# A change to a kernel

A Trainium2 kernel in raw Bass. Each change is traced through the code before it is run; then its result is given, and at the end why.

## The inputs

From the reference program:

~~~python
D_MODEL = 1024
BATCH = 1
SEQ = 512
DEPTH = 2
F32 = jnp.float32
GRID_W = 64
CTX_LEN = 256
N_EVEN = (DEPTH + 1) // 2
N_ODD = DEPTH // 2
DEEPNORM_ALPHA = (2.0 * DEPTH) ** 0.25
DEEPNORM_BETA = (8.0 * DEPTH) ** -0.25
N_MOD = 6
EPS = 1e-6
GDN_HEADS = 4
GDN_DK = 128
GDN_DV = 128
GDN_CONV = 5
GDN_CHUNK = 64
MLA_HEADS = 4
MLA_Q_LORA = 256
MLA_KV_LORA = 256
MLA_NOPE = 128
MLA_ROPE = 64
MLA_DV = 128
Q_BLOCK = 128
ROPE_THETA = 10000.0
NA_HEADS = 8
NA_DH = 64
NA_KH = 8
NA_KW = 16
HG_HEADS = 4
HG_DK = 128
HG_DV = 128
HG_CHUNK = 64
N_EXPERTS = 16
EXPERT_FF = 1024
EC_CAPACITY = 2
GDN_QKV = GDN_HEADS * (2 * GDN_DK + GDN_DV)
EVEN_SPLITS = (GDN_QKV, GDN_HEADS * GDN_DV, 4 * GDN_HEADS, MLA_Q_LORA, MLA_KV_LORA, MLA_ROPE)
EVEN_IN = GDN_QKV + GDN_HEADS * GDN_DV + 4 * GDN_HEADS + MLA_Q_LORA + MLA_KV_LORA + MLA_ROPE
EVEN_MIX = GDN_HEADS * GDN_DV + MLA_HEADS * MLA_DV
NA_QKV = 3 * NA_HEADS * NA_DH
ODD_MIX = NA_HEADS * NA_DH + HG_HEADS * HG_DV
~~~

The reference program's inputs, by name, type and shape:

~~~text
x: float32 [1, 512, 1024]
c: float32 [1, 1024]
ctx: float32 [1, 256, 1024]
c_ctx: float32 [1024]
w_mod: float32 [2, 1024, 6144]
b_mod: float32 [2, 6144]
ln_g: float32 [2, 2, 1024]
ln_b: float32 [2, 2, 1024]
even_w_in: float32 [1, 1024, 2640]
gdn_conv: float32 [1, 5, 1536]
gdn_a_log: float32 [1, 2, 4]
gdn_dt_bias: float32 [1, 2, 4]
gdn_norm: float32 [1, 128]
mla_q_norm: float32 [1, 256]
mla_kv_norm: float32 [1, 256]
mla_w_uq: float32 [1, 256, 768]
mla_w_ukv: float32 [1, 256, 1024]
even_w_out: float32 [1, 1024, 1024]
odd_w_in: float32 [1, 1024, 4096]
na_rpb: float32 [1, 8, 15, 31]
hg_lb: float32 [1, 2, 512]
hg_norm: float32 [1, 128]
odd_w_out: float32 [1, 1024, 1024]
moe_router: float32 [2, 1024, 16]
moe_w_gate: float32 [2, 16, 1024, 1024]
moe_w_up: float32 [2, 16, 1024, 1024]
moe_w_down: float32 [2, 16, 1024, 1024]
~~~

## The kernel

This version passes the check below. Parts that the changes do not touch are left out, as marked.

~~~python
import math
from contextlib import ExitStack
import numpy as np
import concourse.bass as bass
from concourse import mybir
F32 = mybir.dt.float32
I32 = mybir.dt.int32
ALU = mybir.AluOpType
ACT = mybir.ActivationFunctionType
AX = mybir.AxisListType
P = 128
D = 1024
KB = D // P
S_LAT, S_CTX = 512, 256
TOK = S_LAT + S_CTX
NT = TOK // P
CT = S_CTX // P
LT = S_LAT // P
H = 4
HW = H * P
DEPTH = 2
NMOD = 6
EPS = 1e-6
ALPHA = (2.0 * DEPTH) ** 0.25
TAPS = 5
ROPE = 64
GRID = 64
ROWS = S_LAT // GRID
NA_H, NA_D = 8, 64
NA_KH, NA_KW = 8, 16
NE = 16
FF = 1024
CAP_L = 2 * S_LAT // NE
CAP_C = 2 * S_CTX // NE
NEG = -1e30
LEVELS = 7
CW = 256
# ... lines 38 to 42 left out
MOD_PAD = 32
MLA_SCALE = (P + ROPE) ** -0.5
NA_SCALE = NA_D ** -0.5
# ... lines 46 to 78 left out
    where, cols, at = {}, [], 0
# ... lines 80 to 85 left out
CONST, CONST_AT = shape_constants()
RESIDENT = CONST_AT["rope_cos"][0]
def program(nc, t, upto=None, dumps=()):
    es = ExitStack()
    with es:
# ... lines 91 to 93 left out
        def sem(name):
            sem_count[0] += 1
            return es.enter_context(nc.semaphore(name))
        ring = sb("ring", RING * KB * CW)
        X = sb("X", NT * D)[:, :].rearrange("p (t d) -> p t d", t=NT)
        cst = sb("cst", RESIDENT)
# ... lines 100 to 102 left out
        bank = [es.enter_context(nc.psum_tensor(f"bank{i}", [P, 512], F32)) for i in range(8)]
        def C(name):
            a, b = CONST_AT[name]
            return cst[:, a:b]
# ... lines 107 to 133 left out
        ident, ones = C("ident"), C("ones")
        MC = SM(DEPTH, NMOD * KB, 2)
        BMC = SM(DEPTH, NMOD * KB)
        CC = SM(KB, 2)
        CPAD = SM(KB, MOD_PAD)
        COLS = SM(64)
        GQ, GKV = COLS[:, 0:2], COLS[:, 2:4]
        ALOG, DTB = COLS[:, 8:16], COLS[:, 16:24]
        LB, OML, LBX = COLS[:, 24:32], COLS[:, 32:40], COLS[:, 40:48]
        CONVW = SM(12, TAPS)
        ROUT = SM(DEPTH, KB * 32)
        GN = SM(DEPTH, P)
# ... lines 146 to 150 left out
        dve_step = sem("dve_step")
        act_step = sem("act_step")
        pool_step = sem("pool_step")
        loaded = sem("loaded")
# ... lines 155 to 162 left out
            def settle(self):
                if self.n:
                    self.e.wait_ge(self.s, self.n)
            def then(self, ins):
                self(ins)
                self.settle()
        dv, ac, po = Chain(dve_step, nc.vector), Chain(act_step, nc.scalar), Chain(pool_step, nc.gpsimd)
# ... lines 170 to 172 left out
        released = {}
        n_chunks = [0]
        def chunk(src, k, n):
            chunks.append((n_chunks[0], src, k, n))
            n_chunks[0] += 1
            return n_chunks[0] - 1
        def slot(idx, k=KB, n=CW):
            s = idx % RING
            return ring[:, s * KB * CW:s * KB * CW + k * n].rearrange("p (k n) -> p k n", k=k)
# ... lines 182 to 185 left out
        def wait_chunk(pe, idx):
            pe.wait_ge(w_full[idx % RING], loads_until(idx))
        phases, chunks_until = [], []
        def phase(name, pe=None, act=None, dve=None, pool=None):
            phases.append((name, pe, act, dve, pool))
            chunks_until.append(n_chunks[0])
        calls = {}
        def base(name, n):
# ... lines 194 to 252 stand in the diff
                self.l, self.third = l, third
                self.rows, self.cols = bank[banks[0]], bank[banks[1]]
# ... lines 255 to 264 left out
            def pe_rows(self, ks):
                for k in ks:
                    wait_chunk(nc.tensor, self.idxs[k])
                    w = slot(self.idxs[k], 1, MOD_COLS)
                    for g in range(4):
                        mm = nc.tensor.matmul(self.rows[g * MOD_PAD:(g + 1) * MOD_PAD, :], CPAD[:, k, :],
                                              w[:, 0, g * 512:(g + 1) * 512], start=k == 0, stop=k == KB - 1)
                    mm.then_inc(mod_rows, 1)
# ... lines 273 to 277 left out
            def act(self):
                nc.scalar.wait_ge(mod_rows, self.b + KB)
                nc.scalar.activation(self.copy, self.rows[:, :], ACT.Copy).then_inc(mod_copy, 1)
            def dve(self):
# ... lines 282 to 286 left out
                bias = BMC[:, l, c0:c0 + n].rearrange("p (g f a) -> p g f a", g=4, a=1).to_broadcast([P, 4, 4, 2])
                dv.then(nc.vector.tensor_tensor(dst, src, bias, ALU.add))
                for part in (1, 4):
                    if part // 2 == self.third:
                        v = MC[:, l, part * KB:(part + 1) * KB, :]
# ... lines 292 to 333 stand in the diff
                released[idx] = (pj_full, b + i + 1)
            def pe():
                for i, (idx, products, evacuate) in enumerate(jobs):
                    if i == 0 or jobs[i - 1][0] != idx:
# ... lines 338 to 346 stand in the diff
                    if act_after and i in act_after:
                        nc.scalar.wait_ge(pj_dve, bd + i // 2)
# ... lines 349 to 354 stand in the diff
            phase(name, pe=pe, act=act, dve=dve, pool=pool)
        def evac(dst, rows=slice(0, P)):
            def go(eng, bk):
                src = bk[rows, 0:int(np.prod(dst.shape[1:]))]
                if eng is nc.scalar:
                    return nc.scalar.activation(dst, src, ACT.Copy)
                return nc.vector.tensor_copy(dst, src)
            go.dst = dst
            return go
# ... lines 364 to 371 left out
        def feature_jobs(idx, lhs, rhs, kb, cols, dst, silu=False):
            jobs = []
            for a, b_ in cols:
                def products(bk, a=a, b_=b_):
                    for k in range(kb):
                        mm = nc.tensor.matmul(bk[:, 0:b_ - a], lhs(k), rhs(k, a, b_), start=k == 0, stop=k == kb - 1)
                    return mm
                jobs.append((idx, products, evac(dst(a, b_))))
            return jobs
        ALL = [(0, 384), (384, TOK)]
        LAT = [(S_CTX, TOK)]
        def weights_to_features(src, width, dst, cols, at0=0):
# ... lines 384 to 392 left out
        def weights_to_tokens(src, width, dst, tiles, tokens=None):
# ... lines 394 to 399 left out
                    def products(bk, idx=idx, tl=tl, n=c1 - c0):
                        for k in range(KB):
                            lhs = tokens(tl, k) if tokens else UT[:, k, tl * P:(tl + 1) * P]
                            mm = nc.tensor.matmul(bk[:, 0:n], lhs, slot(idx, KB, n)[:, k, :], start=k == 0, stop=k == KB - 1)
                        return mm
                    jobs.append((idx, products, evac(dst(tl, c0, c1))))
            return jobs
        P34 = A(6144, 4, TOK)
        KR = A(9216, TOK)
        QN = A(9984, H, TOK)
        QR = A(13056, 2, TOK)
# ... lines 411 to 413 left out
        ROW = [A(23808, TOK), A(24576, TOK), A(6144, TOK), A(6912, TOK)]
# ... lines 415 to 467 stand in the diff
            iq = chunk(t["mla_w_uq"], 2, H * QKW)
            ik = chunk(t["mla_w_ukv"], 2, H * 2 * P)
            wq, wk = slot(iq, 2, H * QKW), slot(ik, 2, H * 2 * P)
            for h in range(H):
                jobs += feature_jobs(iq, lambda k, h=h: wq[:, k, h * QKW:h * QKW + P], lambda k, a, b_: P34[:, k, a:b_], 2,
                                     ALL, lambda a, b_, h=h: QN[:, h, a:b_])
            for j in range(2):
                for a, b_ in ALL:
                    def products(bk, j=j, a=a, b_=b_):
                        for s in range(2):
                            w0 = (2 * j + s) * QKW + P
                            for k in range(2):
                                mm = nc.tensor.matmul(bk[s * ROPE:(s + 1) * ROPE, 0:b_ - a], wq[:, k, w0:w0 + ROPE],
# ... lines 481 to 489 stand in the diff
                        mm = nc.tensor.matmul(bk[:, :], P34[:, 2 + k, tl * P:(tl + 1) * P],
                                              wk[:, k, :].rearrange("p (h c) -> p h c", h=H)[:, :, P:2 * P],
# ... lines 492 to 522 stand in the diff
            np_ = len(pairs)
            b = base("at", 2 * np_)
# ... lines 525 to 628 left out
                def out(p):
                    nc.vector.wait_ge(at_o, bp + p + 1)
                    dst, src = pairs[p]["dst"]
                    nc.vector.tensor_copy(dst, src(bank[7])).then_inc(at_oc, 1)
# ... lines 633 to 749 left out
        nm_sq, nm_sum, nm_rs, nm_bc, nm_out = (sem(f"nm_{x}") for x in ("sq", "sum", "rs", "bc", "out"))
        dc_g = sem("dc_g")
        cum = {x: sem(f"cum_{x}") for x in ("rows", "sums", "cols", "col_copy", "last", "last_copy", "sum_exps")}
# ... lines 753 to 762 left out
        ab_rows, ab_copy, ab_cols = (sem(f"ab_{x}") for x in ("rows", "copy", "cols"))
# ... lines 764 to 883 left out
                def square(i):
                    x, h = blocks[i]
                    if i >= 4:
                        nc.scalar.wait_ge(nm_sum, 1)
                    nc.scalar.activation(SQ[i % 4], x[:, h, :], ACT.Square).then_inc(nm_sq, 1)
# ... lines 889 to 1346 left out
        gt_sq, gt_rs, gt_ready, gt_full, gt_done = (sem(f"gt_{x}") for x in ("sq", "rs", "ready", "full", "done"))
# ... lines 1348 to 1357 left out
        def gated_norm(l, O, Z, SQ, MIX, tiles, mod=None, fetch=None):
# ... lines 1359 to 1428 left out
        NQ, NK, NV = A(6144, H, S_LAT), A(8192, H, TOK), A(11264, NT, HW)
# ... lines 1430 to 1581 left out
                def out(p):
                    hp, i = pairs[p]
                    nc.vector.wait_ge(at_o, bp + p + 1)
                    nc.vector.tensor_copy(MIXN[:, hp, :].rearrange("p (r w) -> p r w", r=ROWS)[:, :, 16 * i:16 * (i + 1)], bank[6 + p % 2][:, 0:P].rearrange("p (r w) -> p r w", r=ROWS)).then_inc(at_oc, 1)
# ... lines 1586 to 1599 left out
        HQ, ZT = A(6144, H, S_LAT), A(16384, 2, H * TOK)
# ... lines 1601 to 1665 left out
            def products(n, d, j):
                if j == 0:
                    return decays(n, d)
                n_j = P >> j
                at = H * (P - 2 * n_j)
                return FB[n % 2][d].rearrange("p h c -> p (h c)")[:, at:at + H * n_j].rearrange("p (h c) -> p h c", h=H)
# ... lines 1672 to 1703 left out
                def turn(n, d):
                    nc.tensor.wait_ge(hg["fin"], per_tile(n, d))
                    if n:
                        nc.tensor.wait_ge(hg["done"], per_tile(n - 1, d))
                    for h in range(H):
                        mm = nc.tensor.transpose(heads(bk(d, 3)[:, :])[:, h, :], KS[n % 2][d][:, h, :], ident)
                    mm.then_inc(hg["turn"], 1)
# ... lines 1711 to 1782 left out
                nc.scalar.wait_ge(hg["turn"], per_tile(n, d))
# ... lines 1784 to 1958 left out
                def turn(p):
                    if p:
                        nc.tensor.wait_ge(tn_done, bp + p)
                    elif spreads:
                        nc.tensor.wait_ge(bc_done, calls["bcd"])
                    turn_pair(tiles[2 * p], bl + 2 * p, turns, bp + p)
# ... lines 1965 to 2017 left out
        XGL, XGC = A(8192, D), A(9216, D)
# ... lines 2019 to 2079 left out
            def act():
                nc.scalar.wait_ge(rt["log"], o + 1)
                nc.scalar.activation(LGS[:, S_CTX:TOK], bank[0][:, :], ACT.Copy).then_inc(rt["copy"], 1)
                nc.scalar.wait_ge(rt["max"], o + 1)
                nc.scalar.activation(aff, aff, ACT.Exp).then_inc(rt["exp"], 1)
# ... lines 2085 to 2128 left out
        ex = {x: sem(f"ex_{x}") for x in ("gather", "xe", "glat", "gate", "up", "silu", "hid", "turn", "ht", "down", "dl", "ds", "dc",
                                          "dt", "scatter", "added", "ptcur", "xg", "gates", "rows_lat", "rows_ctx", "res")}
# ... lines 2131 to 2134 left out
        def expert_loop(l, with_ctx):
# ... lines 2136 to 2153 left out
            G_, U_, C_, D_, DC_, T_, GA_, SC_ = bank
# ... lines 2155 to 2160 left out
            bl_stored = base("stored_tiles", len(tiles)) + len(tiles)
            YL = A(17408, NT, D) if with_ctx else X
# ... lines 2163 to 2169 stand in the diff
                       ptcur=0 if with_ctx else 1, xg=32 if with_ctx else 16)
            per["res"] = 0
            credit = dict(res=len(tiles), xe=1, silu=1, hid=1, ht=1, dl=1, dc=1 if with_ctx else 0, added=0 if with_ctx else 1)
# ... lines 2173 to 2175 left out
            def at(x, i, n):
                return start[x] + n + i * per[x]
# ... lines 2178 to 2272 left out
            def half(hf):
# ... lines 2274 to 2293 stand in the diff
                    if n == 0:
# ... lines 2295 to 2297 left out
                        nc.tensor.wait_ge(ex["ptcur"], at("ptcur", i, per["ptcur"]))
# ... lines 2299 to 2308 left out
                            nc.tensor.wait_ge(ex["silu"], at("silu", i, nh * e + 1))
# ... lines 2310 to 2320 left out
                            nc.tensor.wait_ge(ex["hid"], at("hid", i, nh * e + 1))
# ... lines 2322 to 2330 left out
                def gate_up_both(i, e):
                    xl, xc = XE[:, :, e * M:e * M + CAP_L], XE[:, :, e * M + CAP_L:(e + 1) * M]
                    for jj in (0, 2):
# ... lines 2334 to 2337 left out
                                nc.tensor.wait_ge(ex["silu"], at("silu", i, nh * e + 1))
# ... lines 2339 to 2346 left out
                                nc.tensor.wait_ge(ex["hid"], at("hid", i, nh * e + 1))
# ... lines 2348 to 2351 left out
                        for j in (jj, jj + 1):
                            for kk in range(2):
# ... lines 2354 to 2356 left out
                                if kk == 1:
                                    mm.then_inc(ex["gate"], 1)
                                for hf in range(2):
                                    mm = nc.tensor.matmul(C_[quarter(2 + hf), :], xc[:, k, :], wu[j](kk, hf), start=k == 0, stop=k == KB - 1)
                            mm.then_inc(ex["up"], 1)
                def down_both(i, e, gathers):
                    nc.tensor.wait_ge(ex["ht"], at("ht", i, nh * e + 1 + 1))
                    nc.tensor.wait_ge(ex["dl"], at("dl", i, e + 1))
                    for jj in (0, 2):
                        w = {}
                        for j in (jj, jj + 1):
# ... lines 2368 to 2375 stand in the diff
                            nc.tensor.wait_ge(ex["ht"], at("ht", i, nh * e + 2 + 1))
                            nc.tensor.wait_ge(ex["dc"], at("dc", i, e + 1))
                        for j in (jj, jj + 1):
                            for kk in range(2):
                                f = 2 * j + kk
                                for hf in range(2):
# ... lines 2382 to 2388 stand in the diff
                        if with_ctx and b_ == 3:
                            nc.tensor.wait_ge(ex["hid"], at("hid", i, nh * e + 2 + 1))
# ... lines 2391 to 2396 stand in the diff
                        mm.then_inc(ex["turn"], 1)
                def down(i, e, steps, gathers, at0):
                    nc.tensor.wait_ge(ex["ht"], at("ht", i, nh * e + 1 + 1))
                    nc.tensor.wait_ge(ex["dl"], at("dl", i, e + 1))
                    for j in range(4):
                        c = at0 + j
# ... lines 2403 to 2410 stand in the diff
                        mm.then_inc(ex["down"], 1)
# ... lines 2412 to 2414 left out
                def skewed_pair(i, first_pair, last_pair):
                    nc.tensor.wait_ge(ex["xe"], at("xe", i, KB + 1))
                    gate_up_both(i, 0)
                    if not first_pair:
                        down_both(i - 1, 1, False)
# ... lines 2420 to 2426 stand in the diff
                    nc.tensor.wait_ge(ex["xe"], at("xe", i, KB + 1))
                    for e in range(2):
                        steps, gathers = e == 0 and not first_pair, e == 1 and not last_pair
# ... lines 2430 to 2432 left out
                        if gathers:
                            gather(i + 1, 0)
# ... lines 2435 to 2445 stand in the diff
                else:
# ... lines 2447 to 2513 left out
            def dve():
                for x in ("xe", "hid", "dl", "dc", "added"):
# ... lines 2516 to 2528 stand in the diff
                    tl, hf = outs[n]
                    nc.vector.wait_ge(ex["scatter"], at("scatter", i, n + 1))
                    y = YACC[:, tl, hf * 512:(hf + 1) * 512]
                    nc.vector.tensor_tensor(y, y, SC_[:, :], ALU.add).then_inc(ex["added"], 1)
# ... lines 2533 to 2569 left out
                        nc.vector.tensor_tensor(HID, SIL, U_[:, :], ALU.mult).then_inc(ex["hid"], 1)
                        if with_ctx:
                            nc.vector.wait_ge(ex["silu"], at("silu", i, nh * e + 2 + 1))
                            nc.vector.tensor_tensor(HIDC[64:P, :], SILC[64:P, :], C_[64:P, :], ALU.mult).then_inc(ex["hid"], 1)
# ... lines 2574 to 2600 left out
                for n, tl in enumerate(tiles):
# ... lines 2602 to 2610 left out
                    elif not with_ctx:
                        nc.vector.wait_ge(loaded, n_loads)
# ... lines 2613 to 2617 left out
                    nc.vector.wait_ge(ln_done, bl + len(tiles))
# ... lines 2619 to 2625 stand in the diff
                                                 bass.IndirectOffsetOnAxis(ap=CURI[:, 0:1], axis=0)).then_inc(ex["xg"], 16)
                    if with_ctx:
                        nc.gpsimd.indirect_dma_start(XGC[0:2 * CAP_C, :], None, TOK_CTX,
                                                     bass.IndirectOffsetOnAxis(ap=CURI[0:2 * CAP_C, 1:2], axis=0)).then_inc(ex["xg"], 16)
# ... lines 2630 to 2685 left out
                        scatter_rows(i)
# ... lines 2687 to 2698 stand in the diff
        gdn_scan()
# ... lines 2700 to 2703 left out
        gated_norm(0, OG, SZ, A(15360, NT, HW), MIX0, list(range(NT)), mod=(1, 1, (5, 6), 27720), fetch=fetch_mla)
# ... lines 2705 to 2712 left out
        gated_norm(1, OH, SG, A(2048, LT, HW), MIXH, list(range(LT)), mod=(1, 2, (5, 6), 17408))
# ... lines 2714 to 2811 left out
~~~

## The check

Each version is built for the chip and then run in the instruction-level simulator with its race detector on. The run must end, and the outputs must be finite and agree with the reference within bounds. A version can fail by a data race, a semaphore race, a deadlock, NaN or inf, wrong values, a read of memory that it has not written, or a refusal by the build. The simulator fills memory that was never written with NaN and refuses most reads of bytes that still belong to an earlier tile.

## Change 1, to the kernel above

~~~diff
--- before.py
+++ after.py
@@ -194,59 +194,66 @@
             b = calls.get(name, 0)
             calls[name] = b + n
             return b
+        def load(dst, src):
+            nc.scalar.dma_start(dst, src).then_inc(loaded, 16)
         def start(mod):
-            n_load = [0]
+            UT = A(0, KB, TOK)
+            EARLY = 3
+            def turn_latent(k):
+                for i in range(LT):
+                    mm = nc.tensor.transpose(bank[k % 4][:, i * P:(i + 1) * P], X[:, CT + i, k * P:(k + 1) * P], ident)
+                mm.then_inc(tr_full_l, 1)
+            def turn_context(k):
+                for i in range(CT):
+                    mm = nc.tensor.transpose(bank[4 + k % 4][:, i * P:(i + 1) * P], X[:, i, k * P:(k + 1) * P], ident)
+                mm.then_inc(tr_full_c, 1)
             def pe():
                 nc.tensor.wait_ge(silu_c, 1)
-                mod.pe_rows(range(KB))
+                mod.pe_rows(range(KB - 1))
+                nc.tensor.wait_ge(loaded, early_loads)
+                for k in range(EARLY):
+                    turn_latent(k)
+                    turn_context(k)
+                mod.pe_rows(range(KB - 1, KB))
                 mod.pe_turn()
+                nc.tensor.wait_ge(mod_added, 1)
+                for k in range(EARLY, KB):
+                    if k >= 4:
+                        nc.tensor.wait_ge(tr_done_l, k - 3)
+                    turn_latent(k)
+                    if k >= 4:
+                        nc.tensor.wait_ge(tr_done_c, k - 3)
+                    turn_context(k)
             def act():
-                def load(dst, src):
-                    nc.scalar.dma_start(dst, src).then_inc(loaded, 16)
-                    n_load[0] += 16
                 ia, ib = CONST_AT["ident"]
                 for dst, src in ((CC, t["cc"].rearrange("p (k n) -> p k n", k=KB)),
                                  (BMC, t["b_mod_cols"].rearrange("p (l n) -> p l n", l=DEPTH)),
                                  (cst[:, ia:ib], t["consts"][:, ia:ib])):
                     nc.scalar.dma_start(dst, src).then_inc(first_loaded, 16)
+                nc.scalar.wait_ge(first_loaded, 48)
+                nc.scalar.wait_ge(pad_zero, 1)
+                nc.scalar.activation(CPAD[:, :, 0:2], CC, ACT.Silu).then_inc(silu_c, 1)
                 load(X[:, 0:CT, :], t["ctx"].rearrange("o (t p) d -> p (o t) d", p=P))
                 load(X[:, CT:NT, :], t["x"].rearrange("o (t p) d -> p (o t) d", p=P))
-                load(COLS[:, 0:2], t["q_gain_cols"])
-                load(COLS[:, 2:4], t["kv_gain_cols"])
-                load(ALOG, t["gdn_a_log"].rearrange("o a b -> o (a b)").to_broadcast([P, 8]))
-                load(DTB, t["gdn_dt_bias"].rearrange("o a b -> o (a b)").to_broadcast([P, 8]))
-                load(LBX, t["hg_lb_cols"])
-                load(CONVW, t["conv_cols"].rearrange("p (k n) -> p k n", k=12))
-                nc.scalar.wait_ge(pad_zero, 1)
-                for l in range(DEPTH):
-                    load(ROUT[:, l, :].rearrange("p (k n) -> p k n", k=KB)[:, :, 0:NE],
-                         t["moe_router"][l].rearrange("(k p) n -> p k n", p=P))
-                load(GN[:, 0, :], t["gdn_norm"].to_broadcast([P, P]))
-                load(GN[:, 1, :], t["hg_norm"].to_broadcast([P, P]))
-                nc.scalar.dma_start(cst[:, ib:RESIDENT], t["consts"][:, ib:RESIDENT]).then_inc(consts_loaded, 16)
-                nc.scalar.wait_ge(first_loaded, 48)
-                nc.scalar.activation(CPAD[:, :, 0:2], CC, ACT.Silu).then_inc(silu_c, 1)
                 mod.act()
-                nc.scalar.wait_ge(loaded, n_load[0])
-                nc.scalar.activation(ALOG, ALOG, ACT.Exp)
-                nc.scalar.wait_ge(lb_sub, 1)
-                nc.scalar.activation(LB, LB, ACT.Exp).then_inc(lb_exp, 1)
+                nc.scalar.wait_ge(mod_added, 1)
+                for k in range(KB):
+                    nc.scalar.wait_ge(tr_full_l, k + 1)
+                    nc.scalar.activation(UT[:, k, S_CTX:TOK], bank[k % 4][:, :], ACT.Identity,
+                                         bias=MC[:, 0, k, 0:1], scale=MC[:, 0, KB + k, 0:1]).then_inc(tr_done_l, 1)
             def dve():
+                nc.vector.memset(CPAD, 0.0)
                 nc.vector.memset(ROUT, 0.0)
-                nc.vector.memset(CPAD, 0.0)
                 nc.vector.drain().then_inc(pad_zero, 1)
-                nc.vector.wait_ge(loaded, total_loads_at_start)
-                nc.vector.tensor_tensor(LB, LBX, LBX, ALU.subtract).then_inc(lb_sub, 1)
-                nc.vector.wait_ge(lb_exp, 1)
-                dv.then(nc.vector.reciprocal(OML, LB))
-                dv.then(nc.vector.tensor_tensor(LB, LB, OML, ALU.mult))
-                dv.then(nc.vector.tensor_tensor(LB, LB, LB, ALU.subtract))
-                dv.then(nc.vector.tensor_scalar(OML, LB, -1.0, 1.0, ALU.mult, ALU.add))
                 mod.dve()
+                for k in range(KB):
+                    nc.vector.wait_ge(tr_full_c, k + 1)
+                    nc.vector.tensor_scalar(UT[:, k, 0:S_CTX], bank[4 + k % 4][:, 0:S_CTX],
+                                            MC[:, 0, KB + k, 1:2], MC[:, 0, k, 1:2], ALU.mult, ALU.add).then_inc(tr_done_c, 1)
             phase("mod0", pe=pe, act=act, dve=dve)
         silu_c, lb_sub, lb_exp, pad_zero = sem("silu_c"), sem("lb_sub"), sem("lb_exp"), sem("pad_zero")
         first_loaded, consts_loaded = sem("first_loaded"), sem("consts_loaded")
-        total_loads_at_start = 16 * 12
+        early_loads, total_loads_at_start = 16 * 2, 16 * 12
         mod_rows, mod_copy, mod_cols, mod_added = (sem(f"mod_{x}") for x in ("rows", "copy", "cols", "added"))
         class Modulation:
             def __init__(self, l, third, banks, at, at_once=True):
@@ -292,42 +299,8 @@
                         dv.then(nc.vector.tensor_scalar(v, v, 1.0, None, ALU.add))
                 nc.vector.drain().then_inc(mod_added, 1)
         tr_full_l, tr_full_c, tr_done_l, tr_done_c = (sem(f"tr_{x}") for x in ("full_l", "full_c", "done_l", "done_c"))
-        def modulated_transpose(l, part_scale, part_shift, with_ctx=True):
-            UT = A(0, KB, TOK)
-            b = base("tr", KB)
-            bc = base("trc", KB) if with_ctx else 0
-            def pe():
-                for k in range(KB):
-                    if k >= 4:
-                        nc.tensor.wait_ge(tr_done_l, b + k - 3)
-                    for i in range(LT):
-                        mm = nc.tensor.transpose(bank[k % 4][:, i * P:(i + 1) * P],
-                                                 X[:, CT + i, k * P:(k + 1) * P], ident)
-                    mm.then_inc(tr_full_l, 1)
-                    if with_ctx:
-                        if k >= 4:
-                            nc.tensor.wait_ge(tr_done_c, bc + k - 3)
-                        for i in range(CT):
-                            mm = nc.tensor.transpose(bank[4 + k % 4][:, i * P:(i + 1) * P],
-                                                     X[:, i, k * P:(k + 1) * P], ident)
-                        mm.then_inc(tr_full_c, 1)
-            def act():
-                for k in range(KB):
-                    nc.scalar.wait_ge(tr_full_l, b + k + 1)
-                    nc.scalar.activation(UT[:, k, S_CTX:TOK], bank[k % 4][:, :], ACT.Identity,
-                                         bias=MC[:, l, part_shift * KB + k, 0:1],
-                                         scale=MC[:, l, part_scale * KB + k, 0:1]).then_inc(tr_done_l, 1)
-            def dve():
-                if with_ctx:
-                    for k in range(KB):
-                        nc.vector.wait_ge(tr_full_c, bc + k + 1)
-                        nc.vector.tensor_scalar(UT[:, k, 0:S_CTX], bank[4 + k % 4][:, 0:S_CTX],
-                                                MC[:, l, part_scale * KB + k, 1:2],
-                                                MC[:, l, part_shift * KB + k, 1:2],
-                                                ALU.mult, ALU.add).then_inc(tr_done_c, 1)
-            phase(f"ut{l}_{part_scale}", pe=pe, act=act, dve=dve)
         pj_full, pj_act, pj_dve = sem("pj_full"), sem("pj_act"), sem("pj_dve")
-        def project(name, jobs, pool=None, act_after=None):
+        def project(name, jobs, pool=None, act_after=None, before={}):
             b = base("pj", len(jobs))
             ba, bd = base("pja", (len(jobs) + 1) // 2), base("pjd", len(jobs) // 2)
             for i, (idx, _, _) in enumerate(jobs):
@@ -338,9 +311,13 @@
                         wait_chunk(nc.tensor, idx)
                     if i >= 8:
                         nc.tensor.wait_ge((pj_act, pj_dve)[i % 2], (ba, bd)[i % 2] + (i - 8) // 2 + 1)
+                    if ("pe", i) in before:
+                        before["pe", i](ba, bd)
                     last = products(bank[i % 8])
                     last.then_inc(pj_full, 1)
             def act():
+                if ("act", 0) in before:
+                    before["act", 0]()
                 for i in range(0, len(jobs), 2):
                     nc.scalar.wait_ge(pj_full, b + i + 1)
                     jobs[i][2](nc.scalar, bank[i % 8]).then_inc(pj_act, 1)
@@ -349,6 +326,8 @@
                         nc.scalar.wait_ge(pj_act, ba + i // 2)
                         act_after[i]()
             def dve():
+                if ("dve", 0) in before:
+                    before["dve", 0]()
                 for i in range(1, len(jobs), 2):
                     nc.vector.wait_ge(pj_full, b + i + 1)
                     jobs[i][2](nc.vector, bank[i % 8]).then_inc(pj_dve, 1)
@@ -415,53 +394,113 @@
         PT = A(25344, 2 * NT, P)
         ROPE_T = A(26880, 1152)
         R_COS, R_SIN, R_SWAP = ROPE_T[:, 0:512], ROPE_T[:, 512:1024], ROPE_T[:, 1024:1152]
+        bias_in, bias_made, banded = [sem(f"bias_in{i}") for i in range(2)], sem("bias_made"), sem("banded")
+        ms_sq, ms_sum, ms_rs, ms_out = (sem(f"ms_{x}") for x in ("sq", "sum", "rs", "out"))
+        lnc_loaded = sem("lnc_loaded")
+        LNR = A(28560, P)[0:4 * KB * DEPTH, :]
+        RN = A(14592, 2, TOK)
         def mla_latents():
             w = t["even_w_in"]
             at = 3 * HW + HW + 16
             UT = A(0, KB, TOK)
-            jobs = weights_to_features(w[:, at:at + 2 * CW], 2 * CW, lambda f, a, b: P34[:, f, a:b], ALL)
-            idx = chunk(w[:, at + 2 * CW:at + 2 * CW + ROPE], KB, ROPE)
-            for a, b_ in ALL:
-                def products(bk, a=a, b_=b_):
+            SQ = [A(23808, 2, TOK), A(25344, 2, TOK)]
+            i_f = [chunk(w[:, at + j * CW:at + (j + 1) * CW], KB, CW) for j in range(2)]
+            i_r = chunk(w[:, at + 2 * CW:at + 2 * CW + ROPE], KB, ROPE)
+            latents = [(f, a, b_) for f in range(4) for a, b_ in ALL]
+            n = len(latents)
+            b, ba, bd = base("pj", n + 2), base("pja", n // 2), base("pjd", n // 2 + 2)
+            for j in range(2):
+                released[i_f[j]] = (pj_full, b + 4 * j + 4)
+            released[i_r] = (pj_full, b + n + 2)
+            def pe():
+                def rotary(i, a, b_):
                     for k in range(KB):
                         for rows in (slice(0, ROPE), slice(ROPE, P)):
-                            mm = nc.tensor.matmul(bk[rows, 0:b_ - a], slot(idx, KB, ROPE)[:, k, :], UT[:, k, a:b_],
+                            mm = nc.tensor.matmul(bank[i][rows, 0:b_ - a], slot(i_r, KB, ROPE)[:, k, :], UT[:, k, a:b_],
                                                   start=k == 0, stop=k == KB - 1)
-                    return mm
-                jobs.append((idx, products, evac(KR[:, a:b_])))
-            project("mla_latents", jobs)
-        bias_in, bias_made, banded = [sem(f"bias_in{i}") for i in range(2)], sem("bias_made"), sem("banded")
-        ms_sq, ms_sum, ms_rs, ms_out = (sem(f"ms_{x}") for x in ("sq", "sum", "rs", "out"))
-        def mla_norm():
-            SQ, RN = A(23808, 2, TOK), A(25344, TOK)
+                    mm.then_inc(pj_full, 1)
+                def square_sums(g):
+                    nc.tensor.wait_ge(ms_sq, g + 1)
+                    for i, (a, b_) in enumerate(ALL):
+                        for k in range(2):
+                            mm = nc.tensor.matmul(bank[2 * g + 2 + i][:, 0:b_ - a], ones, SQ[g][:, k, a:b_], start=k == 0, stop=k == 1)
+                        mm.then_inc(ms_sum, 1)
+                for i, (f, a, b_) in enumerate(latents):
+                    if i % 4 == 0:
+                        wait_chunk(nc.tensor, i_f[i // 4])
+                    for k in range(KB):
+                        mm = nc.tensor.matmul(bank[i][:, 0:b_ - a], slot(i_f[f // 2])[:, k, (f % 2) * P:(f % 2 + 1) * P],
+                                              UT[:, k, a:b_], start=k == 0, stop=k == KB - 1)
+                    mm.then_inc(pj_full, 1)
+                wait_chunk(nc.tensor, i_r)
+                nc.tensor.wait_ge(pj_act, ba + 1)
+                rotary(0, *ALL[0])
+                nc.tensor.wait_ge(consts_loaded, 16)
+                nc.tensor.wait_ge(pj_act, ba + n // 2)
+                nc.tensor.wait_ge(pj_dve, bd + n // 2)
+                square_sums(0)
+                square_sums(1)
+                rotary(1, *ALL[1])
             def act():
+                def out(i):
+                    f, a, b_ = latents[i]
+                    nc.scalar.wait_ge(pj_full, b + i + 1)
+                    nc.scalar.activation(P34[:, f, a:b_], bank[i][:, 0:b_ - a], ACT.Copy).then_inc(pj_act, 1)
+                def square(g):
+                    nc.scalar.wait_ge(pj_act, ba + 2 * g + 2)
+                    nc.scalar.wait_ge(pj_dve, bd + 2 * g + 2)
+                    nc.scalar.activation(SQ[g], P34[:, 2 * g:2 * g + 2, :], ACT.Square).then_inc(ms_sq, 1)
+                ib = CONST_AT["ident"][1]
+                nc.scalar.dma_start(cst[:, ib:RESIDENT], t["consts"][:, ib:RESIDENT]).then_inc(consts_loaded, 16)
+                load(ROPE_T, t["consts"][:, RESIDENT:RESIDENT + 1152])
+                load(COLS[:, 0:2], t["q_gain_cols"])
+                load(COLS[:, 2:4], t["kv_gain_cols"])
+                load(ALOG, t["gdn_a_log"].rearrange("o a b -> o (a b)").to_broadcast([P, 8]))
+                load(DTB, t["gdn_dt_bias"].rearrange("o a b -> o (a b)").to_broadcast([P, 8]))
+                load(LBX, t["hg_lb_cols"])
+                load(CONVW, t["conv_cols"].rearrange("p (k n) -> p k n", k=12))
+                for l in range(DEPTH):
+                    load(ROUT[:, l, :].rearrange("p (k n) -> p k n", k=KB)[:, :, 0:NE],
+                         t["moe_router"][l].rearrange("(k p) n -> p k n", p=P))
+                load(GN[:, 0, :], t["gdn_norm"].to_broadcast([P, P]))
+                load(GN[:, 1, :], t["hg_norm"].to_broadcast([P, P]))
+                for l in range(DEPTH):
+                    for i, rows in enumerate((t["ln_g"], t["ln_b"])):
+                        r = 2 * KB * (2 * l + i)
+                        nc.scalar.dma_start(LNR[r:r + 2 * KB, :], rows[l].rearrange("j (k p) -> (j k) p", p=P)).then_inc(lnc_loaded, 16)
+                out(0)
+                out(2)
+                square(0)
+                out(4)
+                out(6)
+                square(1)
                 nc.scalar.wait_ge(consts_loaded, 16)
-                nc.scalar.dma_start(ROPE_T, t["consts"][:, RESIDENT:RESIDENT + 1152]).then_inc(loaded, 16)
                 for g in range(2):
-                    if g:
-                        nc.scalar.wait_ge(ms_sum, 2 * g)
-                    nc.scalar.activation(SQ, P34[:, 2 * g:2 * g + 2, :], ACT.Square).then_inc(ms_sq, 1)
-                    if g:
-                        nc.scalar.wait_ge(ms_out, 2)
-                    for n, (a, b_) in enumerate(ALL):
-                        nc.scalar.wait_ge(ms_sum, 2 * g + n + 1)
-                        ac.then(nc.scalar.activation(RN[:, a:b_], bank[2 * g + n][:, 0:b_ - a], ACT.Ln,
-                                                     bias=C("eps"), scale=1.0 / (2 * P)))
-                        nc.scalar.activation(RN[:, a:b_], RN[:, a:b_], ACT.Exp, scale=-0.5).then_inc(ms_rs, 1)
-            def pe():
+                    for i, (a, b_) in enumerate(ALL):
+                        nc.scalar.wait_ge(ms_sum, 2 * g + i + 1)
+                        ac(nc.scalar.activation(RN[:, g, a:b_], bank[2 * g + 2 + i][:, 0:b_ - a], ACT.Ln,
+                                                bias=C("eps"), scale=1.0 / (2 * P)))
+                ac.settle()
                 for g in range(2):
-                    nc.tensor.wait_ge(ms_sq, g + 1)
-                    for n, (a, b_) in enumerate(ALL):
-                        for k in range(2):
-                            mm = nc.tensor.matmul(bank[2 * g + n][:, 0:b_ - a], ones, SQ[:, k, a:b_], start=k == 0, stop=k == 1)
-                        mm.then_inc(ms_sum, 1)
+                    nc.scalar.activation(RN[:, g, :], RN[:, g, :], ACT.Exp, scale=-0.5).then_inc(ms_rs, 1)
             def dve():
-                for g in range(2):
-                    nc.vector.wait_ge(ms_rs, 2 * g + 2)
-                    for k in range(2):
-                        v = P34[:, 2 * g + k, :]
-                        nc.vector.scalar_tensor_tensor(v, v, (GQ, GKV)[g][:, k:k + 1], RN, ALU.mult, ALU.mult).then_inc(ms_out, 1)
-            phase("mla_norm", pe=pe, act=act, dve=dve)
+                for i in range(1, n, 2):
+                    f, a, b_ = latents[i]
+                    nc.vector.wait_ge(pj_full, b + i + 1)
+                    nc.vector.tensor_copy(P34[:, f, a:b_], bank[i][:, 0:b_ - a]).then_inc(pj_dve, 1)
+                for i, (a, b_) in enumerate(ALL):
+                    if i:
+                        normed_latents(0)
+                    nc.vector.wait_ge(pj_full, b + n + i + 1)
+                    nc.vector.tensor_copy(KR[:, a:b_], bank[i][:, 0:b_ - a]).then_inc(pj_dve, 1)
+            phase("mla_latents", pe=pe, act=act, dve=dve)
+        def normed_latents(g):
+            if not g:
+                nc.vector.wait_ge(loaded, total_loads_at_start + 16)
+            nc.vector.wait_ge(ms_rs, g + 1)
+            for k in range(2):
+                v = P34[:, 2 * g + k, :]
+                nc.vector.scalar_tensor_tensor(v, v, (GQ, GKV)[g][:, k:k + 1], RN[:, g, :], ALU.mult, ALU.mult).then_inc(ms_out, 1)
         def mla_up():
             jobs = []
             QKW = P + ROPE
@@ -481,9 +520,51 @@
                                                       P34[:, k, a:b_], start=k == 0, stop=k == 1)
                         return mm
                     jobs.append((iq, products, evac(QR[:, j, a:b_])))
+            TMP = ROW[0][:, 0:512]
+            n_q = len(jobs)
             for h in range(H):
                 jobs += feature_jobs(ik, lambda k, h=h: wk[:, k, 2 * h * P:2 * h * P + P],
                                      lambda k, a, b_: P34[:, 2 + k, a:b_], 2, ALL, lambda a, b_, h=h: KN[:, h, a:b_])
+            def rotation(x):
+                def products(bk):
+                    return nc.tensor.matmul(bk[:, :], R_SWAP, x, start=True, stop=True)
+                def rotated(eng, bk):
+                    dv(eng.tensor_tensor(TMP, bk[:, :], R_SIN, ALU.mult))
+                    dv.then(eng.tensor_tensor(x, x, R_COS, ALU.mult))
+                    return dv(eng.tensor_tensor(x, x, TMP, ALU.add))
+                return (ik, products, rotated)
+            before = {}
+            for i, x in ((n_q + 1, KR[:, S_CTX:TOK]), (n_q + 5, QR[:, 0, S_CTX:TOK]), (n_q + 9, QR[:, 1, S_CTX:TOK])):
+                jobs.insert(i, rotation(x))
+            def latent_rest_ready(ba, bd):
+                nc.tensor.wait_ge(ms_out, 4)
+            def queries_out(j):
+                def wait(ba, bd):
+                    nc.tensor.wait_ge(pj_act, ba + n_q // 2 - 1 + j)
+                    nc.tensor.wait_ge(pj_dve, bd + n_q // 2 - 1 + j)
+                return wait
+            def first_constants():
+                nc.scalar.wait_ge(loaded, total_loads_at_start + 16)
+                nc.scalar.activation(ALOG, ALOG, ACT.Exp)
+                nc.scalar.wait_ge(lb_sub, 1)
+                nc.scalar.activation(LB, LB, ACT.Exp).then_inc(lb_exp, 1)
+            def lower_bounds():
+                nc.vector.tensor_tensor(LB, LBX, LBX, ALU.subtract).then_inc(lb_sub, 1)
+                normed_latents(1)
+                nc.vector.wait_ge(lb_exp, 1)
+                dv.then(nc.vector.reciprocal(OML, LB))
+                dv.then(nc.vector.tensor_tensor(LB, LB, OML, ALU.mult))
+                dv.then(nc.vector.tensor_tensor(LB, LB, LB, ALU.subtract))
+                dv(nc.vector.tensor_scalar(OML, LB, -1.0, 1.0, ALU.mult, ALU.add))
+            def latents_ready(ba, bd):
+                nc.tensor.wait_ge(ms_out, 2)
+                nc.tensor.wait_ge(loaded, total_loads_at_start + 16)
+            before["pe", 0] = latents_ready
+            before["pe", n_q] = latent_rest_ready
+            before["pe", n_q + 5] = queries_out(0)
+            before["pe", n_q + 9] = queries_out(1)
+            before["act", 0] = first_constants
+            before["dve", 0] = lower_bounds
             for tl in range(NT):
                 def products(bk, tl=tl):
                     for k in range(2):
@@ -492,31 +573,7 @@
                                               start=k == 0, stop=k == 1)
                     return mm
                 jobs.append((ik, products, evac(VM[:, tl, :])))
-            project("mla_up", jobs)
-        rp_full, lnc_loaded = sem("rp_full"), sem("lnc_loaded")
-        LNR = A(28560, P)[0:4 * KB * DEPTH, :]
-        def mla_rope():
-            rows = [QR[:, 0, S_CTX:TOK], QR[:, 1, S_CTX:TOK], KR[:, S_CTX:TOK]]
-            TMP = ROW[0][:, 0:512]
-            def pe():
-                nc.tensor.wait_ge(loaded, rope_loaded)
-                for i, x in enumerate(rows):
-                    nc.tensor.matmul(bank[i][:, :], R_SWAP, x, start=True, stop=True).then_inc(rp_full, 1)
-            def dve():
-                nc.vector.wait_ge(loaded, rope_loaded)
-                for i, x in enumerate(rows):
-                    nc.vector.wait_ge(rp_full, i + 1)
-                    dv.settle()
-                    dv.then(nc.vector.tensor_tensor(TMP, bank[i][:, :], R_SIN, ALU.mult))
-                    dv.then(nc.vector.tensor_tensor(x, x, R_COS, ALU.mult))
-                    dv.then(nc.vector.tensor_tensor(x, x, TMP, ALU.add))
-            def act():
-                for l in range(DEPTH):
-                    for i, w in enumerate((t["ln_g"], t["ln_b"])):
-                        r = 2 * KB * (2 * l + i)
-                        nc.scalar.dma_start(LNR[r:r + 2 * KB, :], w[l].rearrange("j (k p) -> (j k) p", p=P)).then_inc(lnc_loaded, 16)
-            phase("mla_rope", pe=pe, act=act, dve=dve)
-        rope_loaded = total_loads_at_start + 16
+            project("mla_up", jobs, before=before)
         at_s, at_neg, at_exp, at_p, at_t, at_pt, at_o, at_oc = (
             sem(f"at_{x}") for x in ("scores", "negmax", "exp", "probs", "turned", "turned_copy", "out", "out_copy"))
         def attention(name, pairs, row, pt, scale, pool=None):
@@ -2163,7 +2220,7 @@
             bp = base("turned", nt_pairs) if with_ctx else 0
             extra_loads[0] += 2
             n_loads = total_loads_at_start + 16 + 16 * extra_loads[0]
-            per = dict(gather=KB, xe=KB, glat=2 if with_ctx else 0, gate=8, up=8, silu=2 * nh, hid=2 * nh, turn=2 * nh, ht=2 * nh,
+            per = dict(gather=KB // 4, xe=KB, glat=2 if with_ctx else 0, gate=8, up=8, silu=2 * nh, hid=2 * nh, turn=2 * nh, ht=2 * nh,
                        down=8, dl=2, ds=2 if with_ctx else 0, dt=2 if with_ctx else 0, dc=2 if with_ctx else 0,
                        scatter=0 if with_ctx else NS, added=0 if with_ctx else NS,
                        gates=1 if with_ctx else 0, rows_lat=32 if with_ctx else 0, rows_ctx=32 if with_ctx else 0,
@@ -2274,20 +2331,28 @@
                 return slice(hf * CAP_L, (hf + 1) * CAP_L)
             def quarter(q):
                 return slice(q * CAP_C, (q + 1) * CAP_C)
+            def gathered_lat(k):
+                return GA_[:, (k % 4) * 2 * CAP_L:(k % 4 + 1) * 2 * CAP_L]
+            def gathered_ctx(k):
+                return SC_[:, 256 + (k % 4) * 2 * CAP_C:256 + (k % 4 + 1) * 2 * CAP_C]
             if with_ctx:
                 SC_GATE, SC_UP, SC_DOWN = ((), (1,), (3,), (5,)), ((0,), (2,), (4,), (6,)), ((9,), (10,), (11,), ())
             else:
                 SC_GATE, SC_UP, SC_DOWN = ((),) * 4, ((), (0,), (1,), (2,)), ((5,), (6,), (7,), ())
             SC_GAP = (7, 8) if with_ctx else (3, 4)
             def pe():
-                def gather(i, k):
-                    nc.tensor.wait_ge(ex["xe"], at("xe", i, k + 1))
-                    if k == 0:
+                def gather(i, g):
+                    nc.tensor.wait_ge(ex["xe"], at("xe", i, 4 * g + 1))
+                    if g == 0:
                         nc.tensor.wait_ge(ex["xg"], at("xg", i, per["xg"]))
-                    mm = nc.tensor.transpose(GA_[:, 0:2 * CAP_L], XGL[:, k * P:(k + 1) * P], ident)
+                    for k in range(4 * g, 4 * g + 4):
+                        mm = nc.tensor.transpose(gathered_lat(k), XGL[:, k * P:(k + 1) * P], ident)
                     if with_ctx:
-                        mm = nc.tensor.transpose(GA_[:, 2 * CAP_L:2 * M], XGC[0:2 * CAP_C, k * P:(k + 1) * P],
-                                                 ident[0:2 * CAP_C, 0:2 * CAP_C])
+                        if g == 0 and i:
+                            nc.tensor.wait_ge(ex["ht"], at("ht", i - 1, 2 + 1))
+                        for k in range(4 * g, 4 * g + 4):
+                            mm = nc.tensor.transpose(gathered_ctx(k), XGC[0:2 * CAP_C, k * P:(k + 1) * P],
+                                                     ident[0:2 * CAP_C, 0:2 * CAP_C])
                     mm.then_inc(ex["gather"], 1)
                 def scatter(i, n):
                     tl, hf = outs[n]
@@ -2368,8 +2433,8 @@
                             w[j] = held_chunk(2 * i + e, 8 + j)
                             for kk in range(2):
                                 f = 2 * j + kk
-                                if gathers:
-                                    gather(i + 1, f)
+                                if gathers and f % 4 == 0:
+                                    gather(i + 1, f // 4)
                                 for hf in range(2):
                                     nc.tensor.matmul(D_[half(hf), :], HT[:, f % 4, half(f // 4)], w[j](kk, hf), start=f == 0, stop=f == KB - 1)
                         if jj == 0:
@@ -2382,7 +2447,7 @@
                                     mm = nc.tensor.matmul(DC_[quarter(2 * kk + hf), :], HTC[:, f % 4, quarter(f // 4)], w[j](kk, hf),
                                                           start=j == 0, stop=j == 3)
                             mm.then_inc(ex["down"], 1)
-                def turn(i, e):
+                def turn(i, e, gathers=False):
                     nc.tensor.wait_ge(ex["hid"], at("hid", i, nh * e + 1 + 1))
                     nc.tensor.wait_ge(ex["ht"], at("ht", i, nh * e + 1))
                     for b_ in range(4):
@@ -2391,6 +2456,8 @@
                         mm = nc.tensor.transpose(T_[:, b_ * P:(b_ + 1) * P], HID[:, b_ * P:(b_ + 1) * P], ident)
                     mm.then_inc(ex["turn"], 1)
                     if with_ctx:
+                        if gathers:
+                            nc.tensor.wait_ge(ex["xe"], at("xe", i + 1, KB + 1))
                         for b_ in range(4):
                             mm = nc.tensor.transpose(SC_[:, b_ * 2 * CAP_C:(b_ + 1) * 2 * CAP_C],
                                                      HIDC[64:P, b_ * P:(b_ + 1) * P], ident[64:P, 64:P])
@@ -2403,8 +2470,8 @@
                         wait_w(i, c)
                         for kk in range(2):
                             f = 2 * j + kk
-                            if gathers and 1 <= f <= 6:
-                                gather(i + 1, f + 1)
+                            if gathers and f == 4:
+                                gather(i + 1, 1)
                             for hf in range(2):
                                 mm = nc.tensor.matmul(D_[half(hf), :], HT[:, f % 4, half(f // 4)], columns(c, kk, hf),
                                                       start=f == 0, stop=f == KB - 1)
@@ -2420,7 +2487,7 @@
                     turn(i, 0)
                     gate_up_both(i, 1)
                     down_both(i, 0, not last_pair)
-                    turn(i, 1)
+                    turn(i, 1, not last_pair)
                     if last_pair:
                         down_both(i, 1, False)
                 def pair(i, first_pair, last_pair):
@@ -2435,11 +2502,9 @@
                         turn(i, e)
                         if steps:
                             scatter(i - 1, SC_GAP[1])
-                        if gathers:
-                            gather(i + 1, 1)
                         down(i, e, steps, gathers, 12 * e + 8)
-                for k in range(KB):
-                    gather(0, k)
+                for g in range(2):
+                    gather(0, g)
                 if skewed:
                     for i in range(NP):
                         skewed_pair(i, i == 0, i == NP - 1)
@@ -2516,13 +2581,13 @@
                     if credit[x]:
                         nc.vector.sem_inc(ex[x], credit[x])
                 def gathered(i, k):
-                    nc.vector.wait_ge(ex["gather"], at("gather", i, k + 1))
+                    nc.vector.wait_ge(ex["gather"], at("gather", i, k // 4 + 1))
                     xe = XE[:, k, :].rearrange("p (e m) -> p e m", e=2)
                     s, o = 4 * l, 4 * l + 1
-                    ins = nc.vector.tensor_scalar(xe[:, :, 0:CAP_L], GA_[:, 0:2 * CAP_L].rearrange("p (e m) -> p e m", e=2),
+                    ins = nc.vector.tensor_scalar(xe[:, :, 0:CAP_L], gathered_lat(k).rearrange("p (e m) -> p e m", e=2),
                                                   FOLD[:, s, k, 0:1], FOLD[:, o, k, 0:1], ALU.mult, ALU.add)
                     if with_ctx:
-                        ins = nc.vector.tensor_scalar(xe[:, :, CAP_L:M], GA_[:, 2 * CAP_L:2 * M].rearrange("p (e m) -> p e m", e=2),
+                        ins = nc.vector.tensor_scalar(xe[:, :, CAP_L:M], gathered_ctx(k).rearrange("p (e m) -> p e m", e=2),
                                                       FOLD[:, s, k, 1:2], FOLD[:, o, k, 1:2], ALU.mult, ALU.add)
                     ins.then_inc(ex["xe"], 1)
                 def add(i, n):
@@ -2619,7 +2684,7 @@
             def pool():
                 def fetch(i, first_pair=False):
                     if not first_pair:
-                        nc.gpsimd.wait_ge(ex["gather"], at("gather", i - 1, KB))
+                        nc.gpsimd.wait_ge(ex["gather"], at("gather", i - 1, KB // 4))
                     nc.gpsimd.tensor_copy(CURI, PICKI[:, bass.ds(i, 1), :].rearrange("p a c -> p (a c)"))
                     nc.gpsimd.drain()
                     nc.gpsimd.indirect_dma_start(XGL, None, TOK_LAT,
@@ -2687,12 +2752,9 @@
                 gates(NP - 1)
                 scatter_rows(NP - 1)
             phase(f"experts{l}", pe=pe, act=act, dve=dve, pool=pool)
-        start(Modulation(0, 0, (0, 1), 0))
-        modulated_transpose(0, 1, 0)
+        start(Modulation(0, 0, (3, 7), 27600))
         mla_latents()
-        mla_norm()
         mla_up()
-        mla_rope()
         mla_attention()
         gdn_qkv()
         gdn_prepare()
~~~

### Trace

1. The diff in order.
- `load` becomes shared.
- `start` absorbs the modulated transpose: banks 0-7, UT, `tr_*`, `early_loads` = 32.
- Most small loads move to the next phase.
- `modulated_transpose` is deleted.
- `project` gains `before`.
- `mla_latents` absorbs the norm: SQ pair, RN at 14592, banks 0-7, `pj_*`, `ms_*`.
- `mla_up` absorbs rope and the lower bounds.
- Expert gathers become two groups of four, using GA_ and the upper half of SC_. `turn` gains an `xe` wait.
- The modulation uses banks (3, 7) and offset 27600.

2. `start`, banks. `pe_rows(range(7))` accumulates in bank 3. The early turns k=0,1,2 write banks 0,1,2 and 4,5,6. The last row step closes bank 3, and `pe_turn` goes to bank 7. Could k=3 overwrite banks 3 and 7 too soon? PE waits `mod_added` 1, which follows DVE's bias add out of bank 7, and the columns follow ACT's copy of bank 3. At k=4, `tr_done_l` >= 1 and `tr_done_c` >= 1 free banks 0 and 4; at k=7 the value is 4, for banks 3 and 7. Transposes in other banks leave bank 3's written bits alone, since the Trainium skill's page on PSUM limits a clear to one bank and its quadrants.

3. `start`, data. `ident` is covered because ACT waits `first_loaded` 48 before Silu and PE waits `silu_c`. X needs both loads: PE waits `loaded` 32, and no third load is issued before ACT has met `tr_full_l` 8, so other increments cannot meet that wait. MC is read by ACT after `mod_added`; DVE reads it after its own drain. CPAD and ROUT are zeroed before `pad_zero`, which ACT waits for long before the ROUT loads.

4. Space at 27600. A 512-column copy ends at 28112 and overlaps ROPE_T (26880..28032). The ROPE_T load is issued in the next phase, after ACT has seen `mod_added`, hence after PE has read the copy. LNR starts at 28560, clear of both.

5. Load count against 208. ctx, x = 2. ROPE_T, two gains, ALOG, DTB, LBX and CONVW bring it to 9, ROUT to 11, GN to 13. 13 x 16 = 208 = `total_loads_at_start + 16`. The total agrees.

6. `mla_latents`. Latent i uses bank i. ACT takes 0,2,4,6 and DVE takes 1,3,5,7. `square(0)` needs f=0,1, i.e. i=0..3: two increments from each engine, exactly `ba+2` and `bd+2`; `square(1)` needs four. `rotary(0)` writes bank 0 after `ba+1`, the evacuation of latent 0. The sums write banks 2..5 after all eight evacuations, and `rotary(1)` writes bank 1 after them too. `pj_full` numbers 9 and 10 match DVE's `b+n+i+1`. The weights are released at b+4, b+8, b+10, each the last reader. `pjd` = 4+2 = 6 and `pja` = 4 match.

7. Is there a cycle in that phase? DVE blocks in `normed_latents(0)` on `ms_rs` 1, before copying bank 1. PE's sums need only the first four DVE copies, and ACT then makes `ms_rs`. Nothing waits back on the bank 1 copy. The Ln results are settled before Exp, and `eps` and `ones` follow `consts_loaded`.

8. `mla_up` indices. n_q = 8 + 4 = 12. Rotations land at 13, 17, 21, all odd, so all run on DVE. QR j=0 comes from jobs 8 and 9, the fifth ACT and fifth DVE increments; `queries_out(0)` asks for 12//2-1 = 5 of each. QR j=1 asks for 6. KR is read at job 13, while PE at i=9 already waits `pj_dve` >= bd+1, past both KR copies. The total is 29 jobs: 15 on ACT, 14 on DVE, matching the bases.

9. P34 and RN. Query jobs read P34 0 and 1 after `ms_out` 2. KN jobs read 2 and 3 from job 12 on, after `ms_out` 4. KN's address is left out; if it lies over RN, that same wait closes it, because the fourth `ms_out` follows the last RN read. ROPE_T is covered by PE's `loaded` wait.

10. Does TMP carry a hazard? Sine product and cosine product are settled before the add. The add of job 13 is not settled before job 17 writes TMP: a write after a read on one engine. The Trainium skill's page on the Vector engine names stale reads after writes as the same-engine danger and says the next op does not start until the pipe empties; ScalarE/VectorE queues are strict FIFO. The earlier TMP write was settled, so nothing unordered is written twice. `dv(...)` must return the instruction for `.then_inc(pj_dve, 1)`; `Chain.__call__` is left out and is not guessed at.

11. Lower bounds. DVE makes `lb_sub` before waiting; ACT waits `loaded` 208 and then `lb_sub`, and makes `lb_exp`. PE's job 12 needs `ms_out` 4, made before DVE's `lb_exp` wait. No ring forms.

12. Gather shapes. CAP_L = 64, so slices of 128 columns fill GA_ at 0..512. CAP_C = 32, so slices of 64 fill SC_ at 256..512. The turned HIDC uses SC_ 0..256. `gather` is now 2 per pair, DVE waits k//4+1 and the pool waits KB//4 = 2. Group 1 waits `at("xe", i, 5)`, which with credit 1 means the four reads of group 0 are done.

13. SC_ is now shared, so is there a bank collision? Pair i: `turn(i, 0)` writes SC_ after `xe` KB+1, all gathered reads done. `gather(i+1, 0)` waits `at("ht", i, 3)`, meaning both copies of e=0, SC_ included. `gather(i+1, 1)` waits for four `xe`. `turn(i, 1, True)` waits `at("xe", i+1, 9)`, all eight. `turn(i+1, 0)` waits all four `ht` of pair i. The first pair has no earlier reader within the phase. The last pair issues no gather, so its turn needs no extra wait.

14. Could the new grouping deadlock? In `down_both(i, 0)` the groups go at f=0 and f=4, no later than the old single gathers. In the layer without context, group 0 sits where gather 0 was, and group 1 goes at f=4, where the old code issued gather 5. DVE reads 0..3 need only group 0. Its ordering in the expert phase is left out, and every gather arrives no later than before except 2..4 of the second group boundary.

15. Correcting step 14: without context, the old f=3 issued gather 4 and f=4 issued gather 5, so only k=4 comes one step later. All still precede the end of that `down`, so a `dl` copy placed after the reads is still reachable.

16. Forecast. No fault appears in the printed lines. The riskiest new access is the context gather into SC_ beside the HTC copy, closed by `at("ht", i - 1, 2 + 1)` and the `xe` wait in `turn`. What remains open is the unseen return of `Chain.__call__` and the unseen DVE order; the version is expected to pass.

Verdict before the run: it passes the check (chance of passing: 77 in 100).

### Result

The version was refused by the build.

~~~text
AssertionError: I-11366: 2 semaphore updates (dve_step, pj_dve) on one instruction; bass accepts 1. The compiler would reject pj_dve. Put pj_dve on a later instruction.
  line 2803, in program: @block.vector
  line 2805, in _: run(nc.vector, 2)
  line 2794, in run: parts[which]()
  line 333, in dve: jobs[i][2](nc.vector, bank[i % 8]).then_inc(pj_dve, 1)
~~~

## Trying a fix

The build refuses an instruction that carries two semaphore updates, `dve_step` and `pj_dve`. The last line of `rotated` in `mla_up` wraps the add in `dv(...)`, which, as the message shows, puts `dve_step` on it. That instruction is returned, and `project` chains `.then_inc(pj_dve, 1)` onto it. Change 1 set this off by making the rotation a job; the deleted `mla_rope` had no second increment. Step 10 required the returned instruction but overlooked its update.

The repair must signal `pj_dve` on an instruction with no other update, after the add is complete. Dropping `dv` would suffice for the count, but settling the add and returning a `drain` also orders its read of TMP before the next rotation's write. No other printed `dv` or `ac` result receives a second increment.

~~~diff
--- before.py
+++ after.py
@@ -532,5 +532,6 @@
                     dv(eng.tensor_tensor(TMP, bk[:, :], R_SIN, ALU.mult))
                     dv.then(eng.tensor_tensor(x, x, R_COS, ALU.mult))
-                    return dv(eng.tensor_tensor(x, x, TMP, ALU.add))
+                    dv.then(eng.tensor_tensor(x, x, TMP, ALU.add))
+                    return eng.drain()
                 return (ik, products, rotated)
             before = {}
~~~

The add carries only `dve_step`, and the drain, used with `then_inc` elsewhere in the kernel, carries only `pj_dve`. Each rotation still gives one `pj_dve` increment, so the 14 jobs on DVE and all later bases are unchanged. The added wait counts only DVE's own earlier steps, so it cannot form a ring. The remaining risk is a fault that the build refusal hid, most likely in the regrouped gathers, whose DVE order is partly left out. Chance of passing: 75 in 100.

The patched version passed the check.

The run confirms that one update per instruction satisfies the build, and that the expert gathers forecast as a risk pass too; the patched version was not run on a chip. The patch cures the fault for the check and adds more order than that needs: the settle and the drain hold DVE between a rotation's add and its next job. Whether a bare add with the one shared `TMP` would pass was not run. The check found nothing else to mend.

## Why change 1 failed

The rule that decides the case comes from the build's message: bass accepts one semaphore update on a compute instruction such as the rotation's add. Before the change, the ordinary `evac` jobs kept to it by returning a bare copy or activation, so the increment that `project` chained was the sole one. `mla_rope` used `dv.then` in its own phase and handed nothing to `project`.

On a chip. The build refuses this version, so no program exists and nothing reaches a chip.

The trace in hindsight. Step 10 held the deciding line and dropped it: "`dv(...)` must return the instruction for `.then_inc(pj_dve, 1)`". It asked whether something was returned, never how many updates that instruction then carried.

The printed `then(self, ins)`, which calls `self(ins)` and then waits on `self.s` up to `self.n`, together with `Chain(dve_step, nc.vector)`, made it likely that calling the chain attaches an increment. Step 16 left the matter as an unseen return value, although success of that return is exactly what produces the fault.

Step 10 also rested the TMP reuse on the pipe emptying, while the Trainium skill's page on VectorE says that this gap is not a visibility fence and that a next op which is not held starts earlier. In the refused version no semaphore wait orders job 13's add before job 17's write; the PE waits for job 17 reach only `pj_dve` of job 9. What remains is the in-order queue. In the old `mla_rope`, `dv.then` on the add and `dv.settle()` at the head of each trip gave such a wait. Step 10 saw that the add is not settled, but let the emptying pipe and the in-order queue stand in for the wait. The patched version settles the add again; whether the checker would object without that was not run.

To carry over. When a helper's returned instruction gets `.then_inc` from its caller, check that the helper has not already attached a semaphore update, through a chain wrapper or otherwise. When the wrapper or its settle is taken off, check again which wait covered the scratch buffer's last read.
